# A change to a kernel

A Trainium2 kernel in raw Bass. Each change is traced through the code before it is run; then its result is given, and at the end why.

## The inputs

From the reference program:

~~~python
D_MODEL = 2048
BATCH = 1
SEQ = 512
DEPTH = 1
DEC_BATCH = 8
DEC_SEQ = 1
PAST_LEN = 4096
PAGE_SIZE = 128
MIX_WIDTH = D_MODEL
W_LRU = MIX_WIDTH // 2
LRU_HEADS = 8
LRU_HD = W_LRU // LRU_HEADS
CONV_W = 4
LRU_C = 8.0
W_POOL = MIX_WIDTH - W_LRU
POOL_WINDOWS = (2, 4, 8, 16)
POOL_GROUPS = len(POOL_WINDOWS)
POOL_GD = W_POOL // POOL_GROUPS
POOL_BUF = max(POOL_WINDOWS) - 1
D_FF = 4 * D_MODEL
EPS = 1e-6
kernel_name = "hymba_rglru_pool_decode_step"
_drawn_inputs = setup_inputs
def setup_inputs(seed: int = 0) -> dict:
    key = jax.random.key(seed)
    ks = jax.random.split(key, 24)
    f32 = jnp.float32
    nrm = lambda k, s, sc: jax.random.normal(k, s, f32) * sc
    a0 = jax.random.uniform(ks[10], (DEPTH, W_LRU), f32, 0.9, 0.999)
    base = a0 ** (1.0 / LRU_C)
    lru_lambda = jnp.log(base) - jnp.log1p(-base)
    return {
        "x_prompt": nrm(ks[0], (BATCH, SEQ, D_MODEL), 1.0),
        "x_sample": nrm(ks[1], (DEC_BATCH, DEC_SEQ, D_MODEL), 1.0),
        "state_lru_h": nrm(ks[2], (DEPTH, DEC_BATCH, W_LRU), 0.5),
        "state_conv": nrm(ks[3], (DEPTH, DEC_BATCH, CONV_W - 1, W_LRU), 1.0),
        "state_pool": nrm(ks[4], (DEPTH, DEC_BATCH, POOL_BUF, W_POOL), 1.0),
        "norm_mix_g": 1.0 + nrm(ks[5], (DEPTH, D_MODEL), 0.02),
        "w_in": nrm(ks[6], (DEPTH, D_MODEL, 2 * W_LRU + W_POOL), D_MODEL ** -0.5),
        "conv_w": nrm(ks[7], (DEPTH, CONV_W, W_LRU), CONV_W ** -0.5),
        "conv_b": nrm(ks[8], (DEPTH, W_LRU), 0.01),
        "w_rg_a": nrm(ks[9], (DEPTH, LRU_HEADS, LRU_HD, LRU_HD), LRU_HD ** -0.5),
        "b_rg_a": nrm(ks[11], (DEPTH, W_LRU), 0.01),
        "w_rg_x": nrm(ks[12], (DEPTH, LRU_HEADS, LRU_HD, LRU_HD), LRU_HD ** -0.5),
        "b_rg_x": nrm(ks[13], (DEPTH, W_LRU), 0.01),
        "lru_lambda": lru_lambda,
        "w_pool": nrm(ks[14], (DEPTH, POOL_GROUPS, POOL_GD, POOL_GD), POOL_GD ** -0.5),
        "pool_scale": 0.5 + nrm(ks[15], (DEPTH, W_POOL), 0.05),
        "w_out": nrm(ks[16], (DEPTH, MIX_WIDTH, D_MODEL), MIX_WIDTH ** -0.5),
        "norm_mlp_g": 1.0 + nrm(ks[17], (DEPTH, D_MODEL), 0.02),
        "w_up": nrm(ks[18], (DEPTH, D_MODEL, D_FF), D_MODEL ** -0.5),
        "w_down": nrm(ks[19], (DEPTH, D_FF, D_MODEL), D_FF ** -0.5),
        "norm_final_g": 1.0 + nrm(ks[20], (D_MODEL,), 0.02),
    }
def setup_inputs(seed=0):
    import zlib
    import numpy as np
    out = dict(_drawn_inputs(seed))
    spreads = {}
    factors = {'b_rg_a': 23.486, 'b_rg_x': 8.0, 'norm_mlp_g': 3.25, 'norm_final_g': 8.248}
    for name, (base, spread) in spreads.items():
        noise = np.random.default_rng([zlib.crc32(name.encode()), seed]).standard_normal(out[name].shape)
        drawn = base * np.exp(spread * noise) if base else spread * noise
        out[name] = __import__('jax').numpy.asarray(drawn.astype(out[name].dtype))
    for name, factor in factors.items():
        out[name] = (out[name] * factor).astype(out[name].dtype)
    return out
~~~

## The kernel

This version passes the check below. Parts that the changes do not touch are left out, as marked.

~~~python
from contextlib import ExitStack
import concourse.bass as bass
from concourse import mybir
F32 = mybir.dt.float32
F32R = mybir.dt.float32r
ALU = mybir.AluOpType
ACT = mybir.ActivationFunctionType
AX_X = mybir.AxisListType.X
P = 128
D = 2048
KC = D // P
PROMPT = 512
SAMPLES = 8
TOK = PROMPT + SAMPLES
HALF = TOK // 2
W_LRU = 1024
HEADS = W_LRU // P
CONV_W = 4
WINDOWS = (2, 4, 8, 16)
POOL_BUF = 15
GROUPS = 4
EPS = 1e-6
UNIT = 2 * 256
RING = 4
PAIR_UNITS = 8
IN_PAIRS, OUT_PAIRS = 12, 8
HALF_COLS = PROMPT // 2
FF = 8192
KP = KC // 2
UP_PAIRS = FF // 256
# ... lines 31 to 37 stand in the diff
PRODUCT_BANK = (BANK_A, BANK_B, BANK_A, BANK_C, BANK_B, BANK_D, BANK_C)
WARM = 14 * (512,) + 24 * (128,)
PRODUCT_OPENS = (True, True, False, True, False, True, False)
IN_ORDER, LAST_ORDER = tuple(range(PRODUCTS)), (0, 1, 2, 4, 5, 3, 6)
CUTS = ((0, 6, 12, 18, 24, 28, 32), (0, 6, 12, 18, 22, 26, 32), (0, 2, 8, 14, 20, 26, 32), (0, 2, 8, 14, 20, 26, 32),
        (0, 3, 9, 15, 21, 26, 32), (0, 4, 10, 16, 22, 26, 32), (0, 4, 10, 16, 22, 26, 32), (0, 5, 11, 17, 23, 27, 32))
ROUNDS = 4 * ((2, 3, 4, 5, 6, 7, 0, 1),) + ((2, 3, 4, 5, 6, 1, 7, 0), (7, 6, 2, 3, 0, 4, 5, 1))
SEGMENTS = [(n, CUTS[n][g], CUTS[n][g + 1]) for g, order in enumerate(ROUNDS) for n in order]
FINALS = ROUNDS[-1]
FIRST_FINAL, LAST, LAST_N = len(SEGMENTS) - OUT_PAIRS, len(SEGMENTS) - 1, FINALS[-1]
FIRST_USE, LAST_USE = {}, {}
for _s, (_n, _first, _end) in enumerate(SEGMENTS):
    assert 0 < _end - _first <= WINDOW
    for _kp in range(_first, _end):
        FIRST_USE.setdefault(_kp, _s)
        LAST_USE[_kp] = _s
UP_Q = PRODUCTS * UP_PAIRS
# ... lines 55 to 67 left out
SENT = {}
for _m in range(UP_PAIRS):
    SENT[_m] = SENT.get(_m - 2, 0) + 16 * (3 if in_odd_place(_m) else 2)
# ... lines 71 to 77 stand in the diff
AUX_AT = W_AT + 3 * RING * UNIT * 4
LAST_AT = AUX_AT + 3 * UNIT * 4
ARENA = max(LAST_AT + (1 + SAMPLES + 3 + SAMPLES + POOL_BUF + SAMPLES) * HEADS * 4, AUX_AT + 4 * 2 * 256 * 4)
FORM_SET = FORMS * HALF * 4
PAIR_BYTES = 2 * TOK * 4
STAGE_AT = 6 * 2 * FORM_SET
FREE_Y = 2 * FORM_SET
ROWS_BYTES = KP * 256 * 4
D_ROWS, SHORT_ROWS = WINDOW * 256 * 4, 2 * 256 * 4
D_SLOT = 2 * WINDOW * P * 4
# ... lines 88 to 94 left out
ROWS_OF = {}
# ... lines 96 to 98 left out
    ROWS_OF[_name] = _at
# ... lines 100 to 106 left out
        self.eng, self.sem, self.count, self.shift = eng, sem, 0, 0
# ... lines 108 to 117 left out
        self.shift, self.count = self.saved, self.base + turns * self.per_turn
def build(nc, x_prompt, x_sample, state_lru_h, state_conv, state_pool, norm_mix_g, w_in, conv_w, conv_b,
# ... lines 120 to 122 left out
    with ExitStack() as ctx:
        def sb(name, shape, dt=F32):
            return ctx.enter_context(nc.sbuf_tensor(name, shape, dt))
        def sem(name):
            return ctx.enter_context(nc.semaphore(name))
        sb("arena", [P, ARENA // 4])
        arena_at = nc.sbuf_base - ARENA
        def at_byte(name, offset, shape, dt=F32):
            return nc.alloc_sbuf_tensor_at(name, shape, dt, offset=arena_at + offset)
# ... lines 132 to 139 left out
        aux_raw = at_byte("aux_raw", AUX_AT, [P, UNIT])
# ... lines 141 to 148 left out
        sets = [at_byte(f"forms{o}", o * 2 * FORM_SET, [P, 2, FORMS, HALF], F32R) for o in range(6)]
# ... lines 150 to 158 left out
        slot_at = (Y_LOW_AT + FREE_Y, Y_LOW_AT + FREE_Y + 2 * KP * P * 4, W_AT + 2 * KP * 256 * 4)
        u_high = [at_byte(f"u_high{b}", at, [P, KP, P], F32R) for b, at in enumerate(slot_at)]
        u_low = [at_byte(f"u_low{b}", at + KP * P * 4, [P, KP, P], F32R) for b, at in enumerate(slot_at)]
        parts = at_byte("product_parts", STAGE_AT + 2 * PAIR_BYTES, [P, 4, HALF])
        p1_copy, p5_copy, p57, u2 = (parts[:, n] for n in range(4))
        f_out = [at_byte(f"f_out{b}", STAGE_AT + b * PAIR_BYTES, [P, 4, HALF]) for b in range(2)]
        even_sums = at_byte("even_sums", AUX_AT + KP * P * 4, [P, 3, HALF])
        odd_sums = at_byte("odd_sums", Y_HIGH_AT + FREE_Y + 2 * ROWS_BYTES, [P, 2, HALF])
# ... lines 167 to 173 stand in the diff
        d_even += [at_byte(f"d_even{b}", at, [P, 2, 256]) for b, at in ((2, AUX_AT), (3, AUX_AT + 2 * SHORT_ROWS))]
        d_odd += [at_byte(f"d_odd{b}", at, [P, 2, 256]) for b, at in
                  ((2, AUX_AT + SHORT_ROWS), (3, AUX_AT + 3 * SHORT_ROWS))]
# ... lines 177 to 185 stand in the diff
        ones = sb("ones", [P, P])
        vec = sb("vec", [P, P])
        half_bias = sb("half_bias", [P, 2 * HEADS])
        lru_c = sb("lru_c", [P, 2, HEADS])
        tiny = sb("tiny", [P, 4, HEADS])
        xs_t = sb("xs_t", [P, P])
        xs_rows = sb("xs_rows", [P, P])
# ... lines 193 to 197 left out
        ps = ctx.enter_context(nc.psum_tensor("ps", [P, 8, 512], F32))
        flat = area[:].rearrange("p k t -> p (k t)")
        x_rows = flat[:, 0:4 * D].rearrange("p (t d) -> p t d", t=4)
        STATE_CHUNKS = 3 + SAMPLES
        state_rows = flat[:, 0:STATE_CHUNKS * P].rearrange("p (n f) -> p n f", n=STATE_CHUNKS)
        at = [0]
# ... lines 204 to 213 left out
        at[0] = 0
        pool_in, sum_a, sum_b = work(PEXT), work(PEXT), work(PEXT)
        pooled, head_fix = work(TOK), work(POOL_BUF)
        sample_squares = aux_raw[:].rearrange("p (a t) -> p a t", a=4)
        samples_y, samples_out = xs_rows, xs_t
        x_t_dram = nc.dram_tensor("x_t_spill", (KC, P, PROMPT), F32).ap()
        sums_dram = nc.dram_tensor("sums_spill", (OUT_PAIRS, P, 4, HALF), F32).ap()
# ... lines 221 to 227 stand in the diff
        hi_ready, lo_ready, unit_used = sem("hi_ready"), sem("lo_ready"), sem("unit_used")
# ... lines 229 to 245 left out
                                                       sem("pool_mm"))
# ... lines 247 to 252 stand in the diff
        rows_in = [[sem(f"{which}_rows_in{b}") for b in range(2)] for which in ("even", "odd")]
        t_ready = {r: sem(f"t_ready{r}") for r in (1, 3, 5, 6)}
        u_hi, u_lo, u_used = sem("u_hi"), sem("u_lo"), sem("u_used")
        p1_copied, p5_copied, p57_ready, u2_ready = sem("p1_copied"), sem("p5_copied"), sem("p57_ready"), sem("u2_ready")
        c11_ready, c_ready, f_relu, f_ready = sem("c11_ready"), sem("c_ready"), sem("f_relu"), sem("f_ready")
        f_out_sent = [sem(f"f_out_sent{b}") for b in range(2)]
# ... lines 259 to 267 stand in the diff
        last_added = sem("last_added")
        halves_scaled, half_total, half_mean, half_root, half_rstd = (
            sem("halves_scaled"), sem("half_total"), sem("half_mean"), sem("half_root"), sem("half_rstd"))
        states_stored = sem("states_stored")
# ... lines 272 to 289 left out
        def blocks_at(q):
# ... lines 291 to 293 left out
            else:
                seg = (q - UP_Q) // PRODUCTS
                first, end = SEGMENTS[seg][1:]
# ... lines 297 to 301 left out
        def slot_of(q):
            if q < UP_Q:
                return u_high[q % SLOTS][:], u_low[q % SLOTS][:]
            first, end = SEGMENTS[(q - UP_Q) // PRODUCTS][1:]
            return d_high[q % SLOTS][:, 0:end - first, :], d_low[q % SLOTS][:, 0:end - first, :]
        def halves(v):
            return v.rearrange("p (a t) -> p a t", a=2)
        def column(name, c, step=None):
            return vec[:, bass.ds(ROWS_OF[name] + c, 1)]
        w_in_v = w_in[0].rearrange("(k p) e -> p k e", p=P)
# ... lines 312 to 317 stand in the diff
            return slot if slot < HEADS else HEADS + 2 * pool_group((slot - HEADS) // 2) + slot % 2
        block = ctx.enter_context(nc.Block())
        @block.sync
        def _(sp):
# ... lines 322 to 338 stand in the diff
                    sp.wait_ge(lo_ready, 8 * n + (j - 3))
                    sp.sem_inc(loads, 1)
                sp.dma_start(raw[:, j % RING, :].rearrange("p (k e) -> p k e", k=2), src).then_inc(raw_in[j % RING], 16)
            def load_heads(i):
                sp.dma_start(aux_raw[:, 0:256].rearrange("p (h e) -> p h e", h=2),
                             w_rg_a[0, bass.ds(2 * i, 2)].rearrange("h p e -> p h e")).then_inc(aux_in, 16)
                sp.dma_start(aux_raw[:, 256:512].rearrange("p (h e) -> p h e", h=2),
# ... lines 346 to 348 left out
            def heads_turn(i, first):
                for j in range(RING + 2 if first else 0, PAIR_UNITS):
                    load_x_unit(i, j)
                if first:
                    sp.wait_ge(small_t, 1)
# ... lines 354 to 395 left out
            for seg, (n, first, end) in enumerate(SEGMENTS):
                for i, rows in enumerate((d_even, d_odd)):
# ... lines 398 to 401 left out
                    elif seg == 2:
                        sp.wait_ge(u_used, UP_Q)
                    elif seg == 3:
                        sp.wait_ge(u_lo, first_q(2))
                    else:
                        sp.wait_ge(u_lo, first_q(seg - 2) + (4 if i == 0 else 7))
                    sp.dma_start(rows[rows_set(seg)][:, 0:end - first, :],
                                 w_down_v[:, i, first:end, 256 * n:256 * n + 256]).then_inc(d_rows_in[i][seg % 4], 16)
            for m, (c, t) in enumerate(OUT_TILES):
                sp.wait_ge(y_even if m % 2 == 0 else y_odd, m // 2 + 1)
                sp.dma_start(y_prompt[0, t * P:(t + 1) * P, c * 512:(c + 1) * 512], y_rows[:, m, :]).then_inc(y_stored, 16)
            sp.wait_ge(y_even, 9)
            sp.dma_start(y_sample.rearrange("b s (c f) -> (b s c) f", f=P), samples_out[:]).then_inc(y_stored, 16)
            sp.wait_ge(y_stored, 16 * 17)
        @block.gpsimd
        def _(pool):
            pool.memset(ident[:], 0.0).then_inc(ident_ready, 1)
# ... lines 419 to 426 stand in the diff
                if k == STATE_CHUNKS + 1:
# ... lines 428 to 431 left out
                    pool.dma_start(state_rows[0:96, 1:3, :],
# ... lines 433 to 438 stand in the diff
            for s in spilled:
                pool.wait_ge(s, 16 * 4)
            def load_x2(o):
                pool.dma_start(x2[o % 2][:, :, 0:PROMPT],
                               x_t_dram[2 * o:2 * o + 2].rearrange("k p t -> p k t")).then_inc(x_back[o % 2], 16)
# ... lines 444 to 446 left out
            rows = aux_raw[:].rearrange("p (n f) -> p n f", n=4)
            pool.dma_start(lru_prompt[0, 0, :].rearrange("(c f) -> c f", f=P), rows[0:8, 0, :]).then_inc(states_stored, 16)
            pool.dma_start(lru_sample[0].rearrange("b (c f) -> (b c) f", f=P), rows[8:72, 0, :]).then_inc(states_stored, 16)
            pool.dma_start(conv_prompt[0, 0].rearrange("k (c f) -> (k c) f", f=P), rows[0:24, 1, :]).then_inc(states_stored, 16)
            for b in range(SAMPLES):
                pool.dma_start(conv_sample[0, b, 2, :].rearrange("(c f) -> c f", f=P),
                               rows[24 + 8 * b:32 + 8 * b, 1, :]).then_inc(states_stored, 16)
            pool.dma_start(pool_prompt[0, 0].rearrange("k (c f) -> (k c) f", f=P), rows[0:120, 2, :]).then_inc(states_stored, 16)
            for b in range(SAMPLES):
                pool.dma_start(pool_sample[0, b, POOL_BUF - 1, :].rearrange("(c f) -> c f", f=P),
                               rows[8 * b:8 * b + 8, 3, :]).then_inc(states_stored, 16)
            for o in range(OUT_PAIRS):
                pool.wait_ge(pair_evac, 5 + o)
                pool.dma_start(sums_dram[o], x2[o % 2][:].rearrange("p k (a t) -> p (k a) t", a=2)).then_inc(x2_out[o % 2], 16)
                if o < OUT_PAIRS - 2:
                    pool.wait_ge(blocks_ready, 2 * o + 2)
# ... lines 463 to 485 stand in the diff
                pool.dma_start(parts_dram[m, :, 0], f_high).then_inc(split_sent, 16)
                pool.dma_start(to[:, 0:4, :], f_out[m % 2][:]).then_inc(f_out_sent[m % 2], 16)
                if not in_odd_place(m):
                    pool.dma_start(to[:, 4:FORMS, :], (end_sums if m == UP_PAIRS - 1 else even_sums)[:]).then_inc(f_out_sent[m % 2], 16)
                else:
                    pool.dma_start(to[:, 4:6, :], odd_sums[:]).then_inc(f_out_sent[m % 2], 16)
# ... lines 492 to 510 stand in the diff
                    if SENT_FOR[kp] == seg:
                        load_forms(kp)
# ... lines 513 to 519 stand in the diff
                    pool.wait_ge(u_used, first_q(FIRST_FINAL))
                else:
                    pool.wait_ge(f_out_sent[0], SENT[UP_PAIRS - 2])
                    pool.wait_ge(f_out_sent[1], SENT[UP_PAIRS - 1])
                pool.dma_start(x3[n][:].rearrange("p k (a t) -> p (k a) t", a=2), sums_dram[n]).then_inc(x3_in[i], 16)
            pool.wait_ge(states_stored, 16 * (6 + 2 * SAMPLES))
        @block.tensor
        def _(pe):
            def unit(n, j, buf, high, low):
# ... lines 529 to 531 left out
                for kk in range(2):
                    k = 2 * j + kk
                    first, last = k == 0, k == KC - 1
                    for t in range(2):
                        wh, wl = (w[:, s, kk, t * P:(t + 1) * P] for w in (w_high, w_low))
# ... lines 537 to 542 left out
                        for a in range(2):
                            out = ps[:, 4 * buf + 2 * t + a, 0:HALF]
                            mm = pe.matmul(out, wl, high[:, k, a * HALF:(a + 1) * HALF], start=False, stop=last)
                mm.then_inc(unit_used, 1)
            def split_product(banks, w_col, terms, done):
                for a in range(2):
                    out = ps[:, banks + a, 0:HALF]
                    for m, (slot, col) in enumerate(terms):
                        wh, wl = aux_high[:, col:col + P], aux_low[:, col:col + P]
                        xh = y_high[:, bass.ds(slot, 1), a * HALF:(a + 1) * HALF]
                        xl = y_low[:, bass.ds(slot, 1), a * HALF:(a + 1) * HALF]
                        pe.matmul(out, wh, xh, start=(m == 0), stop=False)
                        pe.matmul(out, wh, xl, start=False, stop=False)
                        mm = pe.matmul(out, wl, xh, start=False, stop=(m == len(terms) - 1))
# ... lines 557 to 568 left out
            def pool_product(n):
# ... lines 570 to 573 left out
                slots = (HEADS + 2 * n, HEADS + 2 * n + 1)
                for t in range(2):
# ... lines 576 to 582 stand in the diff
                for t in range(4):
# ... lines 584 to 595 stand in the diff
            pe.wait_ge(xs_lo, 1)
            for j in range(PAIR_UNITS):
                if 1 <= j < PAIR_UNITS - 1:
                    turn_x(2 * j + 2)
                    turn_x(2 * j + 3)
                if j == PAIR_UNITS - 1:
                    pe.wait_ge(x_staged, KC)
# ... lines 603 to 611 left out
                    for b in range(SAMPLES):
                        mm = pe.transpose(ps[:, 5 + b // 4, 120 * (b % 4):120 * (b % 4) + 120], state_rows[0:120, 3 + b, :],
# ... lines 614 to 661 left out
            for m, (rows, last) in enumerate(((72, lru_last[:]), (88, conv_last[:]), (120, pool_last[:, 0:POOL_BUF, :]),
                                              (64, pool_last[:, POOL_BUF:POOL_BUF + SAMPLES, :]))):
                pe.transpose(ps[0:rows, 4 + m, 0:P], last.rearrange("p j c -> p (j c)"), ident[:]).then_inc(last_t, 1)
# ... lines 665 to 672 left out
            def product(m, r):
                q = PRODUCTS * m + (LAST_ORDER.index(r) if m == ALL_M - 1 else r)
                form, bank_at = PRODUCT_FORM[r], 4 * (m % 2) + PRODUCT_BANK[r]
                out = ps[:, bank_at, 0:HALF]
                wh, wl = slot_of(q)
                tiles = [(s_high[k], s_low[k]) for k in range(KP)]
                if m >= UP_PAIRS:
# ... lines 680 to 689 stand in the diff
                if m >= 2 and r == 5:
# ... lines 691 to 693 left out
                if r == 4:
# ... lines 695 to 708 stand in the diff
            for n in WARM:
                x = s_high[0][:, S3:S3 + (2 if n > HALF else 1), 0:min(n, PROMPT // 2)]
                pe.matmul(ps[:, BANK_D, 0:n], s_high[0][:, A11, 0:P], x, start=True, stop=True)
            for m in range(UP_PAIRS):
                if m == 1:
                    pe.wait_ge(mean_ready, 2)
                for r in range(PRODUCTS):
                    product(m, r)
                    if m == 0 and r == 2:
                        pe.wait_ge(sq_summed, OUT_PAIRS)
                        pe.wait_ge(pair_evac, 12)
                        for a in range(2):
                            for t in range(2):
                                mm = pe.matmul(ps[:, 4 + a, 0:HALF], ones[:], scratch[:, 2 + t, a * HALF:(a + 1) * HALF],
                                               start=(t == 0), stop=(t == 1))
                        mm.then_inc(total_ready, 1)
# ... lines 725 to 729 left out
            def totals(half, col, tiles):
                for t in (2 * half, 2 * half + 1):
                    for a in range(2):
                        mm = pe.matmul(ps[:, 0, col + t:col + t + 1], scratch[:, tiles + a, t * P:(t + 1) * P], ones[:, 0:1],
                                       start=(a == 0), stop=(a == 1))
                return mm
            def turn_back(m):
# ... lines 737 to 746 left out
                for f in range(4):
                    mm = pe.transpose(ps[:, OUT_BANKS[m % 7], f * P:(f + 1) * P], x3[2 * c + f // 2][:, f % 2, t * P:(t + 1) * P],
# ... lines 749 to 771 left out
            pe.transpose(ps[:, 0, P:2 * P], samples_y[:], ident[:]).then_inc(y_t, 1)
# ... lines 773 to 778 stand in the diff
                    act.wait_ge(unit_used, 8 * n + (j - 3))
                act.activation(w_high[:, j % RING].rearrange("p k e -> p (k e)"), raw[:, j % RING, :],
                               ACT.Copy).then_inc(hi_ready, 1)
            def convert_aux(m, landed, user, used):
                act.wait_ge(aux_in, landed)
                if user is not None:
                    act.wait_ge(user, used)
                act.activation(aux_high[:], aux_raw[:], ACT.Copy).then_inc(aux_hi, 1)
            def root(m):
                act.wait_ge(mean_ready, m)
# ... lines 789 to 795 stand in the diff
                                   accum_out=sq_parts[:, t, b:b + 1]).then_inc(sumsq_ready, 1)
# ... lines 797 to 926 left out
            def weights_high(q):
# ... lines 928 to 930 left out
                else:
                    act.wait_ge(u_used, q - SLOTS + 1)
# ... lines 933 to 940 left out
            def f_free(m):
                seg = m - UP_PAIRS
# ... lines 943 to 949 stand in the diff
                    act.wait_ge(f_out_sent[m % 2], SENT[m - 2])
                else:
                    act.wait_ge(x2_out[m], 16 * (OUT_PAIRS // 2))
                    act.wait_ge(out_sq, OUT_PAIRS - 1 + m)
                    act.wait_ge(blocks_ready, 2 * (OUT_PAIRS - 1 + m))
            def up_copies(q):
                m, r = divmod(q, PRODUCTS)
                if r == 3:
                    act.wait_ge(u_used, PRODUCTS * m + 1)
# ... lines 959 to 1010 left out
            def last_square(tile, half):
                at = slice(half * HALF, (half + 1) * HALF)
                act.activation(scratch[:, tile, at], x3[LAST_N][:, tile, at], ACT.Square).then_inc(out_sq, 1)
            def last_scale(half):
                act.wait_ge(out_sq, 2 * OUT_PAIRS + 1 + 2 * half)
                at = slice(half * HALF, (half + 1) * HALF)
# ... lines 1017 to 1024 left out
            def y_tile(m):
                act.wait_ge(half_rstd, 1 + OUT_TILES[m][1] // 2)
                act.wait_ge(y_t, m + 1)
                act.activation(y_rows[:, m, :], ps[:, OUT_BANKS[m % 7], :], ACT.Copy,
                               scale=r_final[:, 3, OUT_TILES[m][1]:OUT_TILES[m][1] + 1]).then_inc(y_even, 1)
# ... lines 1030 to 1075 left out
        def _(dve):
# ... lines 1077 to 1221 left out
            def softplus(part):
                lam = vec[:, ROWS_OF["lam"]:ROWS_OF["lam"] + HEADS]
# ... lines 1224 to 1261 left out
            lam = vec[:, ROWS_OF["lam"]:ROWS_OF["lam"] + HEADS]
            b_a = ROWS_OF["b_a"]
# ... lines 1264 to 1333 left out
            def pool_steps(n, j):
# ... lines 1335 to 1337 left out
                if j == 3:
# ... lines 1339 to 1357 left out
                    src, dst, other, width = pool_in, sum_a, sum_b, 1
                    while width < w:
# ... lines 1360 to 1362 left out
                        src, dst, other, width = dst, other, dst, 2 * width
# ... lines 1364 to 1437 left out
            for n in range(OUT_PAIRS):
                for j in range(PAIR_UNITS):
# ... lines 1440 to 1449 left out
                    if n == 1 and j == 2:
                        dve.wait_ge(last_t, 4)
                        for m, rows in enumerate((72, 88, 120, 64)):
                            dve.tensor_copy(aux_raw[0:rows, m * P:(m + 1) * P], ps[0:rows, 4 + m, 0:P]).then_inc(last_copied, 1)
# ... lines 1454 to 1461 left out
            def block_sums(m, r):
                q = PRODUCTS * m
                b11, b12, b21, b22, sum_at = blocks_at(q)
                if m < UP_PAIRS:
                    landed, count = (rows_in[0][m % 2], rows_in[1][m % 2]), 16 * (m // 2 + 1)
                else:
                    seg = m - UP_PAIRS
                    landed, count = (d_rows_in[0][seg % 4], d_rows_in[1][seg % 4]), 16 * (seg // 4 + 1)
                if r == 1:
                    dve.wait_ge(landed[0], count)
                    if m == 0:
                        dve.wait_ge(states_stored, 16 * (6 + 2 * SAMPLES))
                    else:
                        dve.wait_ge(u_hi, q - 1)
                        dve.wait_ge(u_lo, q - 1)
                    dve.tensor_tensor(sum_at, b12, b11, ALU.subtract).then_inc(t_ready[1], 1)
                if r == 3:
                    dve.wait_ge(landed[1], count)
                    dve.wait_ge(t_ready[1], m + 1)
                    dve.tensor_tensor(b12, b22, b12, ALU.subtract).then_inc(t_ready[3], 1)
                if r == 5:
                    dve.wait_ge(t_ready[3], m + 1)
                    dve.wait_ge(u_hi, q + 2)
                    dve.wait_ge(u_lo, q + 2)
# ... lines 1486 to 1491 left out
            def weights_low(q):
# ... lines 1493 to 1496 left out
                high, low = slot_of(q)
                dve.tensor_tensor(low, weights_of(q), high.bitcast(F32), ALU.subtract).then_inc(u_lo, 1)
            def up_sums(q):
                m, r = divmod(q, PRODUCTS)
                if r == 6 and m < ALL_M - 1:
                    dve.wait_ge(p5_copied, m + 1)
                    dve.wait_ge(u_used, PRODUCTS * m + 4)
# ... lines 1504 to 1506 left out
                if r == 1:
                    dve.wait_ge(p1_copied, m)
                    dve.wait_ge(u_used, PRODUCTS * m - 1)
# ... lines 1510 to 1512 left out
                if r == 2:
                    c = m - 1
                    seg = c - UP_PAIRS
                    dve.wait_ge(u_used, PRODUCTS * m)
                    dve.wait_ge(u2_ready, m)
# ... lines 1518 to 1524 stand in the diff
                        dve.wait_ge(x2_out[c], 16 * (OUT_PAIRS // 2))
# ... lines 1526 to 1571 left out
            def split_low(m):
                dve.wait_ge(f_summed, m + 1)
                for n, (part, first, end) in enumerate(split_parts(m)):
                    dve.wait_ge(split_hi, split_count(m) + n + 1)
                    if end == FORMS:
                        settle()
                    ins = dve.tensor_tensor(part.bitcast(F32R), part, f_high[:, first:end, :], ALU.subtract)
                    if end < FORMS:
                        step(ins)
# ... lines 1581 to 1587 stand in the diff
            def final(i):
                if i == 0:
# ... lines 1590 to 1595 left out
            def final_half(half):
                at = slice(half * HALF, (half + 1) * HALF)
                dve.wait_ge(out_sq, 2 * OUT_PAIRS - 1)
                dve.wait_ge(final_sq, OUT_PAIRS - 2)
                dve.tensor_tensor(scratch[:, 2:4, at], scratch[:, 2:4, at], scratch[:, 0:2, at], ALU.add).then_inc(final_sq, 1)
# ... lines 1601 to 1650 left out
            def y_tile(m):
                dve.wait_ge(half_rstd, 1 + OUT_TILES[m][1] // 2)
                dve.wait_ge(y_t, m + 1)
                dve.tensor_scalar(y_rows[:, m, :], ps[:, OUT_BANKS[m % 7], :],
                                  r_final[:, 3, OUT_TILES[m][1]:OUT_TILES[m][1] + 1], None, ALU.mult).then_inc(y_odd, 1)
# ... lines 1656 to 1674 left out
            dve.wait_ge(states_stored, 16 * (6 + 2 * SAMPLES))
# ... lines 1676 to 1684 left out
            dve.wait_ge(u_used, ALL_Q)
            dve.tensor_tensor(x[:, 1, :], ps[:, bank_of + BANK_C, 0:HALF], x[:, 1, :], ALU.add).then_inc(x3_ready, 1)
            dve.wait_ge(x3_ready, OUT_PAIRS)
            dve.tensor_tensor(by_sample[2], tails[0], tails[0], ALU.mult).then_inc(samples_sq, 1)
# ... lines 1689 to 1698 stand in the diff
        "w_down", "norm_final_g"]
_OUTS = [(1, 512, 2048), (8, 1, 2048), (1, 1, 1024), (1, 1, 3, 1024), (1, 1, 15, 1024), (1, 8, 1024), (1, 8, 3, 1024),
# ... lines 1701 to 1712 left out
    for i, shape in enumerate(_OUTS):
# ... lines 1714 to 1717 left out
~~~

## The check

Each version is built for the chip and then run in the instruction-level simulator with its race detector on. The run must end, and the outputs must be finite and agree with the reference within bounds. A version can fail by a data race, a semaphore race, a deadlock, NaN or inf, wrong values, a read of memory that it has not written, or a refusal by the build. The simulator fills memory that was never written with NaN and refuses most reads of bytes that still belong to an earlier tile. The race detector takes semaphore waits and drains, with what follows from them, as order. Queue order serves between TensorE's matmuls and transposes, except in the row-tile case below; on another engine it does not order a compute instruction's write after an earlier compute instruction's read, whatever the distance. It also counts as data races, when nothing orders them, two engines on one PSUM bank and 32-partition quadrant, reads included; two matmuls from different row tiles of one tiling mode into one bank and quadrant; and two Pool instructions in which different Q7 cores both read or both write the same 16 partitions, the cores being counted from each operand's start partition. A wait on an engine's compute instruction covers its earlier compute instructions. Most reads of SBUF or PSUM bytes last written under another tensor's name are refused, padding included.

## Change 1, to the kernel above

~~~diff
--- before.py
+++ after.py
@@ -31,7 +31,7 @@
 DOWN_KP = FF // 256
 PRODUCTS, FORMS = 7, 7
 SLOTS, WINDOW, D_SETS = 3, 6, 8
-PIECES = ((0, 3), (3, FORMS))
+PIECES, PIECES_1 = ((0, 3), (3, FORMS)), ((0, 3), (4, 5), (5, FORMS), (3, 4))
 A11, S3, A12, A22, S1, S2, S4 = range(FORMS)
 PRODUCT_FORM = (A11, S1, A12, S3, S4, S2, A22)
 BANK_A, BANK_C, BANK_B, BANK_D = range(4)
@@ -71,7 +71,7 @@
 GROUP_ORDER = sorted(range(4), key=lambda c: max(FINALS.index(2 * c), FINALS.index(2 * c + 1)))
 GROUP_READY = [max(FINALS.index(2 * c), FINALS.index(2 * c + 1)) + 1 for c in GROUP_ORDER]
 OUT_TILES = [(c, 2 * half + t) for half in range(2) for c in GROUP_ORDER for t in range(2)]
-OUT_BANKS, LATE_TOTALS = (1, 2, 3, 4, 6, 7, 5), 3
+OUT_BANKS, LATE_TOTALS = (1, 2, 3, 4, 6, 7, 5), 5
 HALF_COLUMNS = ((0, 2), (2, 5))
 H_HIGH_AT, H_LOW_AT, WORK_AT, Y_HIGH_AT, Y_LOW_AT = (n * KC * TOK * 4 for n in range(5))
 W_AT = 5 * KC * TOK * 4
@@ -167,7 +167,7 @@
         odd_sum = at_byte("odd_sum", Y_LOW_AT + FREE_Y + 2 * ROWS_BYTES, [P, HALF])
         end_sums = at_byte("end_sums", STAGE_AT, [P, 3, HALF])
         f_forms = [at_byte(f"f_forms{b}", at, [P, 2, FORMS, HALF], F32R) for b, at in ((0, Y_HIGH_AT + FREE_Y), (1, W_AT))]
-        f_forms += sets[1:] + [at_byte("f_forms7", Y_HIGH_AT, [P, 2, FORMS, HALF], F32R)]
+        f_forms = [f_forms[0], sets[1], f_forms[1]] + sets[2:] + [at_byte("f_forms7", Y_HIGH_AT, [P, 2, FORMS, HALF], F32R)]
         d_sum = at_byte("d_sum", Y_HIGH_AT + 2 * FREE_Y, [P, WINDOW, P])
         d_even = [at_byte(f"d_even{b}", at, [P, WINDOW, 256]) for b, at in enumerate((0, AUX_AT))]
         d_odd = [at_byte(f"d_odd{b}", at, [P, WINDOW, 256]) for b, at in enumerate((D_ROWS, Y_LOW_AT))]
@@ -177,9 +177,9 @@
         d_high = [at_byte(f"d_high{b}", at, [P, WINDOW, P], F32R) for b, at in enumerate(slot_at)]
         d_low = [at_byte(f"d_low{b}", at + D_SLOT // 2, [P, WINDOW, P], F32R) for b, at in enumerate(slot_at)]
         part_out = [at_byte(f"part_out{b}", Y_LOW_AT + D_ROWS + b * PAIR_BYTES, [P, 4, HALF]) for b in range(2)]
-        x3_at = [slot_at[1] + D_SLOT] + [at + b * PAIR_BYTES for at in (Y_HIGH_AT + FREE_Y, W_AT) for b in range(3)] + [STAGE_AT]
+        x3_at = [slot_at[1] + D_SLOT] + [at + b * PAIR_BYTES for at in (Y_HIGH_AT + FREE_Y, 2 * FORM_SET) for b in range(3)] + [STAGE_AT]
         x3 = {n: at_byte(f"x3_{n}", at, [P, 2, TOK]) for n, at in zip(FINALS, x3_at)}
-        y_rows = at_byte("y_rows", 2 * FORM_SET, [P, 16, PROMPT])
+        y_rows = at_byte("y_rows", 4 * FORM_SET, [P, 16, PROMPT])
         rstd = sb("rstd", [P, TOK])
         scratch = sb("scratch", [P, 4, TOK])
         ident = sb("ident", [P, P])
@@ -221,7 +221,9 @@
         parts_dram = nc.dram_tensor("f_parts_spill", (DOWN_KP, P, 2, FORMS, HALF), F32).ap()
         f_high = scratch[:].rearrange("p k (a t) -> p (k a) t", a=2)[:, 0:FORMS, :]
         vectors_in, xs_in, states_in = sem("vectors_in"), sem("xs_in"), sem("states_in")
-        x_in = [sem(f"x_in{b}") for b in range(4)]
+        x_in = [None] + [sem(f"x_in{b}") for b in range(1, 4)]
+        x_first = [sem(f"x_first{n}") for n in range(2)]
+        vectors_pool = sem("vectors_pool")
         raw_in = [sem(f"raw_in{s}") for s in range(RING)]
         loads = sem("loads")
         aux_in, aux_hi, aux_lo = sem("aux_in"), sem("aux_hi"), sem("aux_lo")
@@ -247,6 +249,8 @@
         last_ready, last_t, last_copied = sem("last_ready"), sem("last_t"), sem("last_copied")
         x_back = [sem(f"x_back{b}") for b in range(2)]
         x2_out = [sem(f"x2_out{b}") for b in range(2)]
+        def sums_sent(count):
+            return 16 * (OUT_PAIRS // 2 + count)
         pair_evac = sem("pair_evac")
         blocks_ready, sums_ready, out_sq, sq_summed = sem("blocks_ready"), sem("sums_ready"), sem("out_sq"), sem("sq_summed")
         s_hi, s_lo = sem("s_hi"), sem("s_lo")
@@ -259,9 +263,11 @@
         f_sq, r2_ready = sem("f_sq"), sem("r2_ready")
         d_rows_in = [[sem(f"d_{which}_in{b}") for b in range(4)] for which in ("even", "odd")]
         f_summed, split_hi, split_sent = sem("f_summed"), sem("split_hi"), sem("split_sent")
-        forms_in = [[sem(f"forms_in{kp}_{piece}") for piece in range(len(PIECES))] for kp in range(D_SETS)]
-        sums_sent = [sem(f"sums_sent{b}") for b in range(2)]
-        x3_in, x3_ready = [sem(f"x3_in{i}") for i in range(OUT_PAIRS)], sem("x3_ready")
+        forms_in = [[sem(f"forms_in{kp}_{piece}") for piece in range(len(PIECES_1 if kp == 1 else PIECES))]
+                    for kp in range(D_SETS)]
+        x3_in, x3_ready = x_back + [sem(f"x3_in{i}") for i in range(2, OUT_PAIRS)], sem("x3_ready")
+        def x3_landed(i):
+            return 16 * (OUT_PAIRS // 2 + 1) if i < 2 else 16
         final_sq, final_scaled = sem("final_sq"), sem("final_scaled")
         y_t, y_even, y_odd = sem("y_t"), sem("y_even"), sem("y_odd")
         y_stored, samples_sq, samples_ready = sem("y_stored"), sem("samples_sq"), sem("samples_ready")
@@ -312,6 +318,11 @@
         w_out_v = w_out[0].rearrange("(k p) e -> p k e", p=P)
         w_up_v = w_up[0].rearrange("(u i p) e -> p i u e", p=P, i=2)
         w_down_v = w_down[0].rearrange("(u i p) e -> p i u e", p=P, i=2)
+        def small_rows(name):
+            a = ROWS_OF[name]
+            return aux_raw[a:a + {"conv_w": CONV_W * HEADS, "g_mix": KC, "g_mlp": KC, "g_final": KC}.get(name, HEADS), 0:P]
+        def by_tile(v):
+            return v.rearrange("(c f) -> c f", f=P)
         def pool_group(n):
             return len(WINDOWS) - 1 - n
         def y_row(slot):
@@ -322,17 +333,13 @@
             def load_x(b):
                 sp.dma_start(x_rows[:, :, b * 512:(b + 1) * 512],
                              x_prompt[0, :, b * 512:(b + 1) * 512].rearrange("(t p) d -> p t d", p=P)).then_inc(x_in[b], 16)
-            load_x(0)
-            for name, src in (("g_mix", norm_mix_g[0]), ("g_mlp", norm_mlp_g[0]), ("g_final", norm_final_g),
-                              ("conv_b", conv_b[0]), ("b_a", b_rg_a[0]), ("b_x", b_rg_x[0]),
-                              ("lam", lru_lambda[0]), ("pool_scale", pool_scale[0])):
-                rows = src.rearrange("(c f) -> c f", f=P)
-                a = ROWS_OF[name]
-                sp.dma_start(aux_raw[a:a + rows.shape[0], 0:P], rows).then_inc(vectors_in, 16)
-            a = ROWS_OF["conv_w"]
-            sp.dma_start(aux_raw[a:a + CONV_W * HEADS, 0:P],
-                         conv_w[0].rearrange("k (c f) -> (k c) f", f=P)).then_inc(vectors_in, 16)
-            sp.dma_start(xs_rows[:], x_sample.rearrange("b s (c f) -> (b s c) f", f=P)).then_inc(xs_in, 16)
+            def load_x_first(n):
+                sp.dma_start(x_rows[:, :, n * 256:(n + 1) * 256],
+                             x_prompt[0, :, n * 256:(n + 1) * 256].rearrange("(t p) d -> p t d", p=P)).then_inc(x_first[n], 16)
+            load_x_first(0)
+            for name, src in (("b_a", b_rg_a[0]), ("b_x", b_rg_x[0]), ("lam", lru_lambda[0])):
+                sp.dma_start(small_rows(name), by_tile(src)).then_inc(vectors_in, 16)
+            load_x_first(1)
             def load(n, j, src, first=False):
                 if not first:
                     sp.wait_ge(hi_ready, 8 * n + (j - 3))
@@ -419,8 +426,8 @@
             pool.wait_ge(ident_ready, 1)
             pool.affine_select(out=ident[:], in_=ident[:], compare_op=ALU.not_equal, fill=1.0, base=0,
                                pattern=[[-1, P]], channel_multiplier=1).then_inc(ident_ready, 1)
-            pool.dma_start(conv_sample[0, :, 0:2, :], state_conv[0, :, 1:3, :]).then_inc(states_stored, 16)
-            pool.dma_start(pool_sample[0, :, 0:POOL_BUF - 1, :], state_pool[0, :, 1:POOL_BUF, :]).then_inc(states_stored, 16)
+            pool.dma_start(small_rows("conv_b"), by_tile(conv_b[0])).then_inc(vectors_pool, 16)
+            pool.dma_start(small_rows("pool_scale"), by_tile(pool_scale[0])).then_inc(vectors_pool, 16)
             for k in range(KC):
                 pool.wait_ge(x_staged, k + 1)
                 pool.dma_start(x_t_dram[k], scratch[:, k % 4, 0:PROMPT]).then_inc(spilled[k % 4], 16)
@@ -433,6 +440,8 @@
                                    state_conv[0].rearrange("(t b) k (c f) -> (b k c) t f", t=2, f=P)).then_inc(states_in, 16)
                     pool.dma_start(state_rows[0:120, 3:11, :],
                                    state_pool[0].rearrange("b k (c f) -> (k c) b f", f=P)).then_inc(states_in, 16)
+            pool.dma_start(conv_sample[0, :, 0:2, :], state_conv[0, :, 1:3, :]).then_inc(states_stored, 16)
+            pool.dma_start(pool_sample[0, :, 0:POOL_BUF - 1, :], state_pool[0, :, 1:POOL_BUF, :]).then_inc(states_stored, 16)
             pool.wait_ge(pooled_lo, 4)
             pool.wait_ge(pooled_hi, 4)
             pool.wait_ge(last_ready, 1)
@@ -463,23 +472,28 @@
                     pool.wait_ge(out_sq, o + 1)
                     pool.wait_ge(x2_out[o % 2], 16 * (o // 2 + 1))
                     load_x2(o + 2)
-            def load_forms(kp, pieces=range(len(PIECES))):
+            def load_piece(kp, piece):
+                first, end = (PIECES_1 if kp == 1 else PIECES)[piece]
+                pool.dma_start(f_forms[kp % D_SETS][:, :, first:end, :].bitcast(F32),
+                               parts_dram[kp, :, :, first:end, :]).then_inc(forms_in[kp % D_SETS][piece], 16)
+            def load_forms(kp):
+                pool.wait_ge(split_sent, 16 * (kp + 1))
+                pool.wait_ge(f_out_sent[kp % 2], SENT[kp])
                 if kp == 0:
                     pool.wait_ge(u_lo, UP_Q - PRODUCTS)
                 elif kp == 1:
-                    pool.wait_ge(u_lo, UP_Q)
-                elif kp < D_SETS and 1 not in pieces:
                     pool.wait_ge(u_used, UP_Q - 3)
-                elif kp < D_SETS:
+                else:
                     pool.wait_ge(u_used, UP_Q)
                 if kp >= 4:
                     pool.wait_ge(u_used, first_q(SENT_FOR[kp] + 1))
-                pool.wait_ge(split_sent, 16 * (kp + 1))
-                pool.wait_ge(f_out_sent[kp % 2], SENT[kp])
-                for piece in pieces:
-                    first, end = PIECES[piece]
-                    pool.dma_start(f_forms[kp % D_SETS][:, :, first:end, :].bitcast(F32),
-                                   parts_dram[kp, :, :, first:end, :]).then_inc(forms_in[kp % D_SETS][piece], 16)
+                load_piece(kp, 0)
+                load_piece(kp, 1)
+                if kp == 1:
+                    pool.wait_ge(u_used, UP_Q - 1)
+                    load_piece(kp, 2)
+                    pool.wait_ge(u_used, UP_Q)
+                    load_piece(kp, 3)
             def send_f(m):
                 pool.wait_ge(f_ready, m + 1)
                 to = parts_dram[m, :, 1]
@@ -492,19 +506,17 @@
                     pool.dma_start(to[:, 6, :], odd_sum[:]).then_inc(f_out_sent[m % 2], 16)
             for m in range(UP_PAIRS - 2):
                 send_f(m)
-            load_forms(0)
-            load_forms(2, (0,))
-            load_forms(1)
-            load_forms(2, (1,))
-            load_forms(3)
-            send_f(UP_PAIRS - 2)
+            for kp in range(4):
+                load_forms(kp)
             def send_sums(seg):
                 pool.wait_ge(c_ready, UP_PAIRS + seg + 1)
                 pool.wait_ge(c11_ready, UP_PAIRS + seg + 1)
                 pool.dma_start(sums_dram[SEGMENTS[seg][0]].rearrange("p r t -> p (r t)"),
                                part_out[seg % 2][:].rearrange("p r t -> p (r t)"),
-                               accum_op=ALU.add).then_inc(sums_sent[seg % 2], 16)
+                               accum_op=ALU.add).then_inc(x2_out[seg % 2], 16)
             for seg in range(FIRST_FINAL):
+                if seg == 4:
+                    send_f(UP_PAIRS - 2)
                 if seg == SUMS_SEG:
                     send_f(UP_PAIRS - 1)
                 for kp in range(4, DOWN_KP):
@@ -513,7 +525,7 @@
                 send_sums(seg)
             for i, n in enumerate(FINALS):
                 before = max(seg for seg in range(FIRST_FINAL) if SEGMENTS[seg][0] == n)
-                pool.wait_ge(sums_sent[before % 2], 16 * (before // 2 + 1))
+                pool.wait_ge(x2_out[before % 2], sums_sent(before // 2 + 1))
                 if i == 0:
                     pool.wait_ge(u_lo, first_q(2))
                 elif i < OUT_PAIRS - 1:
@@ -576,7 +588,9 @@
                     split_product(4 * (n % 2) + 2 * t, None, [(slots[k], k * 256 + t * P) for k in range(2)],
                                   pool_mm if t == 1 else None)
             def turn_x(k):
-                if k % 4 == 0:
+                if k < 4 and k % 2 == 0:
+                    pe.wait_ge(x_first[k // 2], 16)
+                elif k % 4 == 0:
                     pe.wait_ge(x_in[k // 4], 16)
                 if k >= 3:
                     pe.wait_ge(x_staged, k - 2)
@@ -584,12 +598,14 @@
                     mm = pe.transpose(ps[:, 4 + k % 3, t * P:(t + 1) * P], x_rows[:, t, k * P:(k + 1) * P], ident[:])
                 mm.then_inc(x_t, 1)
             pe.wait_ge(ident_ready, 2)
-            for k in range(3):
+            for k in range(2):
                 turn_x(k)
-            pe.wait_ge(vectors_in, 16 * 9)
+            pe.wait_ge(vectors_pool, 16 * 2)
+            pe.wait_ge(vectors_in, 16 * 7)
             pe.transpose(ps[:, 3, 0:VECTORS], aux_raw[0:VECTORS, 0:P], ident[0:VECTORS, 0:VECTORS]).then_inc(small_t, 1)
             pe.wait_ge(xs_in, 16)
             pe.transpose(ps[:, 3, P:2 * P], xs_rows[:], ident[:]).then_inc(small_t, 1)
+            turn_x(2)
             turn_x(3)
             pe.wait_ge(small_copied, 2)
             pe.wait_ge(xs_hi, 1)
@@ -680,10 +696,9 @@
                     _, first, end = SEGMENTS[m - UP_PAIRS]
                     tiles = [(v[:, 0], v[:, 1]) for v in (f_forms[kp % D_SETS] for kp in range(first, end))]
                     for kp in range(first, end):
-                        if FIRST_USE[kp] == m - UP_PAIRS and r < 2:
-                            pe.wait_ge(forms_in[kp % D_SETS][r], 16 * (kp // D_SETS + 1))
+                        if FIRST_USE[kp] == m - UP_PAIRS and r in ((0, 1, 4, 6) if kp == 1 else (0, 1)):
+                            pe.wait_ge(forms_in[kp % D_SETS][(0, 1, 4, 6).index(r)], 16 * (kp // D_SETS + 1))
                 pe.wait_ge(u_hi, q + 1)
-                pe.wait_ge(u_lo, q + 1)
                 if m >= 2 and r == 0:
                     pe.wait_ge(c11_ready, m - 1)
                     pe.wait_ge(c_ready, m - 1)
@@ -695,14 +710,18 @@
                     pe.wait_ge(p5_copied, m + 1)
                 if r == 6:
                     pe.wait_ge(p57_ready, m + 1)
-                for k, (high, low) in enumerate(tiles):
-                    if m == 0 and r == 0:
+                steps = [(kind, k) for kind in range(3) for k in range(len(tiles))]
+                if q == 0 or 1 <= m < UP_PAIRS:
+                    steps = [(kind, k) for k in range(len(tiles)) for kind in range(3)]
+                for at, (kind, k) in enumerate(steps):
+                    if q == 0 and kind == 0:
                         pe.wait_ge(s_hi, 2 * k + 2)
                         pe.wait_ge(s_lo, 2 * k + 2)
-                    xh, xl, last = high[:, form, :], low[:, form, :], k == len(tiles) - 1
-                    pe.matmul(out, wh[:, k, :], xh, start=(PRODUCT_OPENS[r] and k == 0), stop=False, skip_group_check=True)
-                    pe.matmul(out, wh[:, k, :], xl, start=False, stop=False, skip_group_check=True)
-                    mm = pe.matmul(out, wl[:, k, :], xh, start=False, stop=last, skip_group_check=True)
+                    if kind == 2 and k == 0:
+                        pe.wait_ge(u_lo, q + 1)
+                    w, x = wl if kind == 2 else wh, tiles[k][1 if kind == 1 else 0]
+                    mm = pe.matmul(out, w[:, k, :], x[:, form, :], start=(PRODUCT_OPENS[r] and at == 0), stop=at == len(steps) - 1,
+                                   skip_group_check=True)
                 mm.then_inc(u_used, 1)
             pe.wait_ge(pair_evac, 11)
             pe.wait_ge(s_hi, 2)
@@ -773,6 +792,11 @@
         @block.scalar
         def _(act):
             order = Order(act, act_order)
+            act.dma_start(small_rows("g_mix"), by_tile(norm_mix_g[0])).then_inc(vectors_in, 16)
+            act.dma_start(small_rows("conv_w"), conv_w[0].rearrange("k (c f) -> (k c) f", f=P)).then_inc(vectors_in, 16)
+            act.dma_start(xs_rows[:], x_sample.rearrange("b s (c f) -> (b s c) f", f=P)).then_inc(xs_in, 16)
+            act.dma_start(small_rows("g_mlp"), by_tile(norm_mlp_g[0])).then_inc(vectors_in, 16)
+            act.dma_start(small_rows("g_final"), by_tile(norm_final_g)).then_inc(vectors_in, 16)
             def convert(n, j, first=False):
                 act.wait_ge(raw_in[j % RING], 32 * n + 16 * (j // RING + 1))
                 if not first:
@@ -789,7 +813,8 @@
                 act.activation(scratch[:, 1, :], scratch[:, 0, :], ACT.Sqrt).then_inc(root_ready, 1)
             def squares(j):
                 b = j // 2
-                act.wait_ge(x_in[b], 16)
+                for landed in x_first if b == 0 else x_in[b:b + 1]:
+                    act.wait_ge(landed, 16)
                 for t in (2 * (j % 2), 2 * (j % 2) + 1):
                     act.wait_ge(sumsq_ready, 4 * b + t + 1)
                     act.activation(ps[:, 7, :], x_rows[:, t, b * 512:(b + 1) * 512], ACT.Square,
@@ -943,7 +968,7 @@
                 if seg >= FIRST_FINAL + 2:
                     act.wait_ge(x3_ready, seg - FIRST_FINAL - 1)
                 elif seg >= 2:
-                    act.wait_ge(sums_sent[seg % 2], 16 * (seg // 2))
+                    act.wait_ge(x2_out[seg % 2], sums_sent(seg // 2))
                 elif m >= UP_PAIRS:
                     act.wait_ge(u_used, UP_Q)
                 elif m >= 2:
@@ -1518,7 +1543,7 @@
                     if seg >= FIRST_FINAL + 2:
                         dve.wait_ge(x3_ready, seg - FIRST_FINAL - 1)
                     elif seg >= 2:
-                        dve.wait_ge(sums_sent[seg % 2], 16 * (seg // 2))
+                        dve.wait_ge(x2_out[seg % 2], sums_sent(seg // 2))
                     elif 2 <= c < UP_PAIRS:
                         dve.wait_ge(f_out_sent[c % 2], SENT[c - 2])
                     elif c < 2:
@@ -1581,7 +1606,7 @@
                 ins.then_inc(f_ready, 1)
             def pair_final(i):
                 seg, x = FIRST_FINAL + i, x3[FINALS[i]][:].rearrange("p k (a t) -> p (k a) t", a=2)
-                dve.wait_ge(x3_in[i], 16)
+                dve.wait_ge(x3_in[i], x3_landed(i))
                 dve.wait_ge(c_ready, UP_PAIRS + seg + 1)
                 dve.wait_ge(c11_ready, UP_PAIRS + seg + 1)
                 dve.tensor_tensor(x, part_out[seg % 2][:], x, ALU.add).then_inc(x3_ready, 1)
@@ -1689,10 +1714,10 @@
             dve.wait_ge(samples_sq, 3)
             dve.tensor_tensor(sample_squares[:, 0, :], sample_squares[:, 0, :], sample_squares[:, 2, :],
                               ALU.add).then_inc(samples_sq, 1)
-            y_tile(1)
-            y_tile(3)
+            for m in (1, 3, 5):
+                y_tile(m)
             half_norm(1)
-            for m in range(5, 16, 2):
+            for m in range(7, 16, 2):
                 y_tile(m)
 _INS = ["x_prompt", "x_sample", "state_lru_h", "state_conv", "state_pool", "norm_mix_g", "w_in", "conv_w", "conv_b",
         "w_rg_a", "b_rg_a", "w_rg_x", "b_rg_x", "lru_lambda", "w_pool", "pool_scale", "w_out", "norm_mlp_g", "w_up",
~~~

### Trace

1. The hunks in order:
- `PIECES_1`: four pieces for kp 1.
- `LATE_TOTALS` 3 to 5.
- `f_forms`: kp 1 moves to `sets[1]`, kp 2 to W_AT.
- `x3_at` second trio moves to `2 * FORM_SET`; `y_rows` moves to `4 * FORM_SET`.
- `x_in[0]` is replaced by `x_first[0..1]`; `vectors_pool` is new.
- `sums_sent` semaphores fold into `x2_out`; `forms_in` gets four entries for kp 1; `x3_in[0..1]` become `x_back`.
- Small vector loads are spread over SP, Pool and ACT.
- State copies move after the spill loop.
- `load_forms` gets new waits; `send_f(UP_PAIRS - 2)` moves from before the segment loop to `seg == 4`.
- `turn_x`, the vector transposes, forms waits and product matmul order change; `u_lo` is waited at kind 2.
- `squares`, `f_free` and the DVE waits follow the renames; `y_tile(5)` comes before `half_norm(1)`.

2. Addresses. FORM_SET = 7\*260\*4 = 7280, a set is 14560. H_LOW 33280, WORK 66560, Y_HIGH_AT 99840, Y_LOW_AT 133120, W_AT 166400, AUX_AT 190976. STAGE_AT 87360, PAIR_BYTES 4160. `sets[1]` is 14560 to 29120, `f_forms[0]` 114400 to 128960. The new trio of x3 is 14560 to 27040 and `y_rows` is 29120 to 61888, so these two are disjoint.

3. Do the kp 1 pieces match the products? PRODUCT_FORM by index is 0, 4, 2, 1, 6, 5, 3. Pieces 0 (forms 0 to 2) and 1 (form 4) wait `u_used` UP_Q - 3, which is r 0..3 of m 31, readers of 0, 4, 2, 1. Piece 2 (forms 5, 6) waits UP_Q - 1, which adds r 4 and 5. Piece 3 (form 3) waits UP_Q. The PE waits at r 0, 1, 4, 6 for exactly forms 0..2, 4, 5..6, 3. This closes. kp 2 at W_AT waits `u_used` UP_Q; PE reached that only after `pe.wait_ge(u_lo, q + 1)` for the last up product, so the up weights had been split.

4. Product order. Are partial sums opened properly? `start=(PRODUCT_OPENS[r] and at == 0)` is the first step and `stop` the last. `wl` appears only at kind 2, and the first kind 2 step has k = 0 in both orders, so `u_lo` is waited before the first read of the low weights. For q = 0 the tile waits are at kind 0 of each k, first of its three. Closed.

5. Semaphore merges. `x_back[b]` gets four `load_x2` increments, 64; the x3 load makes 80, and `x3_landed` gives 16\*(4+1) = 80. `x2_out[b]` gets 64 from the pair sends; `sums_sent(1)` = 80 for segment 0 or 1. seg 2 waits `sums_sent(1)` on `x2_out[0]`: 80. The old count was 16. Consistent.

6. Start. `vectors_in`: three on SP plus g_mix, conv_w, g_mlp, g_final on ACT = 7, and PE waits 16\*7. `vectors_pool` is 2. `x_first[0]` covers columns 0..255, k 0 and 1; `x_first[1]` covers k 2 and 3. `squares` for b 0 waits for both. `turn_x(3)` needs `x_staged` 1, from turn 0. No cycle shows here.

7. Pool order at the change to the down phase. Before: `load_forms` calls, then `send_f(UP_PAIRS - 2)`, then `for seg`. After: `for kp in range(4): load_forms(kp)`, then segs 0 to 3 each run `send_sums(seg)`, and only at `seg == 4` is `send_f(30)` issued. `send_sums(3)` holds Pool at `pool.wait_ge(c_ready, UP_PAIRS + seg + 1)`, 36. So send_f(30) cannot start until down segment 3 has been multiplied and combined. Question: does anything up to segment 3 need the bytes that send_f(30) reads?

8. What send_f(30) reads: `f_high` (scratch), `f_out[0]`, and either `even_sums` or, if `in_odd_place(30)`, `odd_sums` and `odd_sum`. The body of `in_odd_place` is left out, so both cases are worked.
- Case even: `even_sums` is AUX_AT + 4096, to AUX_AT + 7216. `d_even[3]` is AUX_AT + 4096 and `d_odd[3]` AUX_AT + 6144, each 2048 bytes. Sets 2 and 3 have two rows, and the only two-row segments are 0 (n 2, 0..2) and 1 (n 3, 0..2); the rest have at least 3. So one of segments 0 and 1 lands its rows on `even_sums`.
- Case odd: `odd_sums` is Y_HIGH_AT + 14560 + 16384 = 130784 to 132864. `d_sum` starts at 99840 + 29120 = 128960. Segment 0 takes 2\*512 = 1024 bytes, segment 2 takes 1536, ending 130496. Segment 3 is (5, 0, 4): 2048 bytes, ending 131008, which is 224 bytes into `odd_sums`. `block_sums(35, 1)` writes it through `sum_at`, whose slice in `blocks_at` is left out but must hold the four blocks.

9. Which wait protects those bytes? Completion of the sum sends is known only from `f_out_sent[0]` reaching `SENT[30]`; the Trainium skill's DMA page says only the full completion increment shows a transfer is done, and that queue placement is no substitute. The kernel before the change passes a race detector, so on the chain to segment 1's rows (even) or segment 3's `d_sum` (odd) some unchanged instruction waits, directly or through another engine, for send_f(30) to complete. The SP branch for segs 0 and 1 is left out, so its wording is not seen. No changed line removes or moves such a wait: the changed `load_forms` still waits only `SENT[kp]` for kp 0..3 before the loop, and the changed `f_free` and DVE waits only rename `sums_sent`.

10. Closing the loop. The protecting wait sits before the rows of segment 1 at the latest (even) or `d_sum` of segment 3 (odd). It needs `f_out_sent[0]` at `SENT[30]`. That needs send_f(30), which Pool issues after `send_sums(3)`, which needs `c_ready` 36, hence the products of segment 3, hence those rows and that `d_sum`. Both cases form a cycle. Before the change send_f(30) stood ahead of `send_sums(0)`, needed only `f_ready` 31, and the cycle was absent.

11. A second link points the same way. `f_high` is a single buffer in scratch: pair 31's high parts cannot replace pair 30's until `split_sent` covers send_f(30). If ACT's queue puts pair 31's split before the copies of segment 3, ACT stops as well. Its lines and SUMS_SEG are left out, so this adds only a possibility.

12. Remaining places. `y_tile` 1, 3, 5 are tiles of half 0 (indices 0..7), so they need only `half_rstd` 1. The PE side that uses LATE_TOTALS is left out. `states_stored` keeps its total of 6 + 2\*SAMPLES sends, and the state copies are DRAM to DRAM, with no reader of their destinations in the printed lines.

13. Weighing. The form pieces, vector counts and merged semaphores hold. The late send_f(30) is the fault: its source bytes are reused by segment 1 or segment 3, before the point where Pool now sends them. With the protecting wait that the clean earlier version implies, the engines wait on each other on every schedule; only if that order came from elsewhere would it be a data race. The forecast is a deadlock around the first down segments.

Verdict before the run: it deadlocks (chance of passing: 12 in 100).

### Result

The version failed with a data race.

~~~text
RaceCondition: Single-core race (core 0)
READ(odd_sums_90) without proper synchronization with prior op WRITE(d_sum_96) which is DVE instruction #1345, but this READ is only synchronized with DVE instructions through #1344. The current op is SDMA packets on SWDGE queue 0 (qPoolDynamic) engines 0,1,2,3,4,5,6,7,8,9,10,11,12,13,14,15 (#184 on engine 0).
Prior Instruction I-24185 : DVE TensorTensor wait:S[u_lo]>=254 out=[dt.float32@d_sum_96_set:[[768, 128], [1, 512]]] in=[dt.float32@d_even0_97_set+128:[[1536, 128], [256, 4], [1, 128]], dt.float32@d_even0_97_set:[[1536, 128], [256, 4], [1, 128]]] op=AluOpType.add  update:S[t_ready5]++1
Current Instruction I-1227 :  PL DMACopy out=[dt.float32@f_parts_spill_set+13980460:[[3640, 128], [1, 520]]] in=[dt.float32@odd_sums_90_set:[[520, 128], [1, 520]]] queue=qPoolDynamic mode=Copy oob_is_err=True cce_op=AluOpType.bypass single_packet=False ant_dge_precooked=False  update:S[f_out_sent0]+=16
~~~

## Trying a fix

Step 8's odd case and step 13's closing race alternative found it: I-1227 reads `odd_sums` in the delayed `send_f(30)`. I-24185's `u_lo` 254 = 7*36+2 identifies segment 4's r 5 sum; segment 3 overwrites too. Restoring the send before `send_sums(0)` preserves its bytes.

~~~diff
--- before.py
+++ after.py
@@ -516,5 +516,5 @@
                                accum_op=ALU.add).then_inc(x2_out[seg % 2], 16)
             for seg in range(FIRST_FINAL):
-                if seg == 4:
+                if seg == 0:
                     send_f(UP_PAIRS - 2)
                 if seg == SUMS_SEG:
~~~

The send again stands after the first four form loads and before `send_sums(0)`, as in the passing kernel. The completion of that sum, now counted as 80 on `x2_out[0]`, replaces the old wait one for one. Semaphore totals and allocations stay unchanged. The remaining risk is a fault in the later segments or finals, which the stopped run never reached; the recounted addresses and counts make that less likely than a pass. Chance of passing: 83 in 100.

The patched version passed the check.

The pass confirms that the earlier send closes the reported race and that no later fault fails the check; the patched version was not run on a chip. It cures the fault by restoring order that the kernel had, without a new wait. It gives up one part of the change, the delay of `send_f(UP_PAIRS - 2)` behind `send_sums(3)`. The other hunks passed only together.

## Why change 1 failed

The deciding rule is that bytes may be reused only after something orders the new write behind the earlier read. Before the change the send stood ahead of `send_sums(0)`, and the waits on that sum's semaphore likely covered it. A chip would be harmed: `send_sums(3)` waits for `c_ready` 36, so the code itself puts segment 3's overwrite before the delayed send.

The trace in hindsight. Step 9 went wrong. It looked only for the completion of the sum sends on `f_out_sent[0]`, though the reuse needs only their reads to be over, and a later send's full increment on the same rings can show that too. From the earlier pass it inferred that "some unchanged instruction waits" for `send_f(30)`, and step 10 built a cycle on that. The run reached `send_f(30)`, so no cycle held Pool before it.

The protection likely was not a wait naming that send. Before the change, the waits on `sums_sent[seg % 2]` for segment 2, in `f_free` on ACT and on DVE, came after `send_sums(0)` and so could cover the send ahead of it: within one ring a later packet's write comes after an earlier packet's read. Which of them came ahead of segment 3's `d_sum` write is not seen in the printed lines. Once the send moved behind `send_sums(3)`, the renamed waits on `x2_out` lost that cover. The patched version, which moves only this send back, passes with the renamed waits.

No wait printed for ACT or DVE names `send_f(30)`. DVE's `f_out_sent[c % 2], SENT[c - 2]` holds only for c < `UP_PAIRS`, so it stops at pair 29. The printed waits of `block_sums` for the down segments name only landings, `u_hi`, `u_lo` and `t_ready`. Step 8's odd case had the overlap right to the byte, and step 7 the issue order. Step 13 rested its forecast of a deadlock on the same inferred wait and ranked the true outcome, a data race, second.

To carry over. When a DMA is moved later on its queue, find every wait on the DMAs it used to precede: those waits may have covered its source bytes, and they stop doing so after the move. Do not assume that a wait naming the moved DMA exists unless it is printed.
